# A change to a kernel

A Trainium2 kernel in raw Bass. Each change is traced through the code before it is run; then its result is given, and at the end why.

## The inputs

From the reference program:

~~~python
D_MODEL = 1024
BATCH = 1
SEQ = 1024
DEPTH = 1
GRID_W = 64
CTX_LEN = 256
HEAD_DIM = 64
A_HEADS = 8
A_KV_HEADS = 2
A_WINDOW = 128
A_BLOCK = 128
B_HEADS = 8
NA_MAX_KH = 8
NA_KW = 16
NA_ROW_BLOCK = 2
A_WIDTH = A_HEADS * HEAD_DIM
A_KV_WIDTH = A_KV_HEADS * HEAD_DIM
B_WIDTH = B_HEADS * HEAD_DIM
MIX_WIDTH = A_WIDTH + B_WIDTH
IN_COLS = A_WIDTH + 2 * A_KV_WIDTH + 3 * B_WIDTH
FFN_HIDDEN = -(-8 * D_MODEL // (3 * 256)) * 256
N_MOD = 6
ROPE_BASE = 10000.0
EPS = 1e-6
CHUNK = 64
N_MIXERS = 4
GLA_HEADS = 4
GLA_DK = (D_MODEL // 2) // GLA_HEADS
GLA_DV = D_MODEL // GLA_HEADS
GLA_GATE_RANK = 16
GLA_TAU = 16.0
GLA_IN = 2 * GLA_HEADS * GLA_DK + 2 * GLA_HEADS * GLA_DV + GLA_GATE_RANK
POOL_WINDOWS = (2, 4, 8, 16)
POOL_GROUPS = len(POOL_WINDOWS)
POOL_GW = D_MODEL // POOL_GROUPS
SSD_DINNER = 2 * D_MODEL
SSD_HEADDIM = 64
SSD_HEADS = SSD_DINNER // SSD_HEADDIM
SSD_GROUPS = 4
SSD_HPG = SSD_HEADS // SSD_GROUPS
SSD_STATE = 128
SSD_CONV = 4
SB_HEADS = 16
def setup_inputs(seed=0):
    out = dict(first_inputs(seed))
    for name, value in second_inputs(seed + 1).items():
        if name != "x":
            out[name + "_2"] = value
    return out
def setup_inputs(seed=0):
    import zlib
    import numpy as np
    out = dict(_drawn_inputs(seed))
    spreads = {}
    factors = {'norm1_g': 3.813,
     'qn_a': 8.0,
     'kn_a': 8.0,
     'sink_a': 8.0,
     'qn_b': 8.0,
     'kn_b': 8.0,
     'rpb_b': 8.0,
     'on_a': 3.027,
     'on_b': 3.03,
     'ffn_norm_w_2': 4.519,
     'final_norm_w_2': 2.851,
     'gla_norm_w_2': 5.305,
     'ffn_conv_b_2': 4.504}
    for name, (base, spread) in spreads.items():
        noise = np.random.default_rng([zlib.crc32(name.encode()), seed]).standard_normal(out[name].shape)
        drawn = base * np.exp(spread * noise) if base else spread * noise
        out[name] = __import__('jax').numpy.asarray(drawn.astype(out[name].dtype))
    for name, factor in factors.items():
        out[name] = (out[name] * factor).astype(out[name].dtype)
    return out
~~~

## The kernel

This version passes the check below. Parts that the changes do not touch are left out, as marked.

~~~python
from contextlib import ExitStack
import numpy as np
import concourse.bass as bass
from concourse import mybir
F = mybir.dt.float32
R = mybir.dt.float32r
BF = mybir.dt.bfloat16
ALU = mybir.AluOpType
ACT = mybir.ActivationFunctionType
AX = mybir.AxisListType.X
KB = 1024
BIG = 1.0e30
C_ID, C_ONE, C_BLK, C_PERM, C_SUF, C_DV, C_ML, C_MR = [128 * i for i in range(8)]
C_IND = 1024
C_EPS = 1026
C_N = 1032
V_BMOD, V_N1, V_QA, V_KA, V_QB, V_KB, V_ONA, V_ONB = 0, 48, 56, 57, 58, 59, 60, 64
V_N2, V_MIX, V_FFN, V_FIN, V_GLN, V_CW, V_CB = 68, 76, 84, 92, 100, 108, 240
V_N = 288
M_MOD, M_CMOD, M_G1, M_GC, M_QA, M_QB, M_G2, M_RAW = 0, 48, 64, 72, 80, 81, 82, 96
M_N = 144
DNG = [5, 5, 4, 4, 4]
NPM = 6
NH = 22
# ... lines 25 to 28 left out
    def ffn(gu, dn):
        out, h = [], 0
        order = ffn_order()
        for kind, a in order:
            if kind == "gu":
                out += [(gu + "g", a), (gu + "u", a)]
            else:
                out += [(dn, a * 8 + m) for m in range(8)]
        return out
# ... lines 38 to 43 left out
def ffn_order():
    order, done, start = [], 0, 0
    for g, n in enumerate(DNG):
        while done < min(start + n + 1, NH):
            order.append(("gu", done))
            done += 1
        order.append(("dn", g))
        start += n
    return order
def sqrt_table():
    return lambda e: e.preload_act_table_set("sqrt_and_others")
def activation(*a, **k):
    return lambda e: e.activation(*a, **k)
def matmul(*a, **k):
    return lambda e: e.matmul(*a, **k)
def memset(*a, **k):
    return lambda e: e.memset(*a, **k)
def reciprocal(*a, **k):
    return lambda e: e.reciprocal(*a, **k)
def scalar_tensor_tensor(*a, **k):
    return lambda e: e.scalar_tensor_tensor(*a, **k)
def tensor_copy(*a, **k):
    return lambda e: e.tensor_copy(*a, **k)
def tensor_reduce(*a, **k):
    return lambda e: e.tensor_reduce(*a, **k)
def tensor_scalar(*a, **k):
    return lambda e: e.tensor_scalar(*a, **k)
def tensor_tensor(*a, **k):
    return lambda e: e.tensor_tensor(*a, **k)
def tensor_tensor_reduce(*a, **k):
    return lambda e: e.tensor_tensor_reduce(*a, **k)
def transpose(*a, **k):
    return lambda e: e.transpose(*a, **k)
def build(nc, T, out):
    B0 = 16512
    names = {}
    def at(name, off, shape, dt):
        return nc.alloc_sbuf_tensor_at(name, shape, dt, offset=off)
    o = B0
    cst = at("cst", o, [128, C_N], F); o += C_N * 4
    vec = at("vec", o, [128, V_N], F); o += V_N * 4
    mv = at("mv", o, [128, M_N], F); o += M_N * 4
    idb = at("idb", o, [128, 128], BF); o += 256
    mlb = at("mlb", o, [128, 128], BF); o += 256
    mrb = at("mrb", o, [128, 128], BF); o += 256
    snk = at("snk", o, [128, 16], F); o += 64
    csl = at("csl", o, [128, 16], F); o += 64
    nmx = at("nmx", o, [128, 32], F); o += 128
    den = at("den", o, [128, 32], F); o += 128
    rdn = at("rdn", o, [128, 32], F); o += 128
    oss = at("oss", o, [128, 16], F); o += 64
    ors = at("ors", o, [128, 16], F); o += 64
    ege = at("ege", o, [128, 4, 16], F); o += 256
    dsn = at("dsn", o, [128, 32], F); o += 128
    o = (o + 31) // 32 * 32
    A_RAW, A_W = o, o + 12 * KB
# ... lines 100 to 102 left out
    AH = o
    hh = at("hh", o, [128, 8, 1024], R); o += 32 * KB
    hl = at("hl", o, [128, 8, 1024], R); o += 32 * KB
    U = o
    with ExitStack() as ctx:
        sem = lambda n: ctx.enter_context(nc.semaphore(n))
        S = [ctx.enter_context(nc.psum_tensor(f"S{i}", [128, 1024], F)) for i in range(3)]
        M = [ctx.enter_context(nc.psum_tensor(f"M{i}", [128, 512], F)) for i in range(2)]
        class Queue:
            def __init__(self, name):
                self.name, self.sem, self.n, self.items, self.seen = name, sem("s_" + name), 0, [], {}
            def wait(self, *toks):
                for s, v in toks:
                    if self.seen.get(s.name, 0) < v:
                        self.seen[s.name] = v
                        self.items.append(lambda e, s=s, v=v: e.wait_ge(s, v))
            def run(self, f, *toks):
                self.wait(*toks)
                self.items.append(f)
            def op(self, f, *toks):
                self.wait(*toks)
                self.n += 1
                self.items.append(lambda e: f(e).then_inc(self.sem, 1))
                return (self.sem, self.n)
        pe, act, dve, pool, sp = (Queue(n) for n in ("pe", "act", "dve", "pool", "sp"))
        def load(s, n, dst, src, *toks):
            sp.run(lambda e: e.dma_start(dst, src).then_inc(s, 16), *toks)
            return (s, 16 * n)
        class Ring:
            def __init__(self, n):
                self.n, self.i, self.readers, self.held = n, 0, [()] * n, None
            def take(self):
                if self.i % self.n == self.held:
                    self.i += 1
                k = self.i % self.n
                self.i += 1
                return k, self.readers[k]
        slots = Ring(3)
        mslot = Ring(2)
# ... lines 142 to 147 left out
        def src_of(kind, m):
            if kind == "mod":
                return T["w_mod0"][m], 1024
            if kind in ("d1", "d2"):
                g = m // 8
                k0, k = sum(DNG[:g]), DNG[g]
                return T["w_" + kind][m % 8][:, 128 * k0:128 * (k0 + k)], 128 * k
            return T["w_" + kind][m], 1024
        def load_slab():
            i = cur["load"]
            if i >= (len(plan) if raw_gate else NPM + 18):
                return
            cur["load"] += 1
            src, n = src_of(*plan[i])
            j = i % 3
            loaded[i] = load(s_raw[j], i // 3 + 1, raw[:, j, 0:n], src, *(raw_free[i - 3] if i >= 3 else ()), *raw_gate)
# ... lines 164 to 182 left out
        def split_ahead():
            while cur["split"] < min(at_slab["done"] + 2, at_slab["hold"]):
                split_slab()
        def next_slab(kind):
            i = at_slab["i"]
            at_slab["i"] += 1
            assert plan[i][0] == kind, (plan[i], kind)
            return split[i]
        def slab_done(w_i, tok):
            w_free[w_i] = (tok,)
            at_slab["done"] += 1
            split_ahead()
        class Product:
            def __init__(self, kind, kt, mm, hi, lo, toks, ctx_act=None):
                self.k_, self.w_i, wt = next_slab(kind)
                self.kt, self.mm, self.hi, self.lo, self.toks, self.cx = kt, mm, hi, lo, toks, ctx_act
                self.j, free = slots.take()
                pe.wait(*wt, *free)
                if ctx_act is not None:
                    self.jc, cfree = mslot.take()
                    pe.wait(*cfree)
            def step(self, k, count=False):
                kt, mm, j = self.kt, self.mm, self.j
                pe.wait(*self.toks[k])
                wk, vk = wh[:, self.k_, k, 0:mm], wl[:, self.k_, k, 0:mm]
                for n, (w, x) in enumerate(((wk, self.hi), (wk, self.lo), (vk, self.hi))):
# ... lines 209 to 220 left out
                return (pe.sem, pe.n)
        def gemm(kind, kt, mm, hi, lo, toks, fill=(), done=None, ctx_act=None):
            p = Product(kind, kt, mm, hi, lo, toks, ctx_act)
            fill = list(fill)
            for k in range(kt):
                t = p.step(k, done is not None)
                if done is not None:
                    done.append(t)
                if fill:
                    f = fill.pop(0)
                    if f is not None:
                        f()
            return (p.j, p.tok) if ctx_act is None else (p.j, p.jc, p.tok)
        def gemm_pair(kinds, mms, hi, lo, toks, ctx_act=None, fill=()):
            a = Product(kinds[0], 8, mms[0], hi, lo, toks, ctx_act)
            b = Product(kinds[1], 8, mms[1], hi, lo, toks, ctx_act)
# ... lines 237 to 247 left out
            return (a.j, a.tok), (b.j, b.tok)
        def all_of(toks):
            return tuple(x for t in toks for x in t)
        s_c = sem("s_c")
# ... lines 252 to 254 left out
        ID = cst[:, C_ID:C_ID + 128]
        EPS = cst[:, C_EPS:C_EPS + 1]
        hch = at("hch", U, [128, 8, 256], R)
        hcl = at("hcl", U + 8 * KB, [128, 8, 256], R)
        P_QB, P_KA, P_KB, P_V = U, U + 16 * KB, U + 21 * KB, U + 41 * KB
        P_QA, P_CS = U + 66 * KB, U + 82 * KB
        P_SQ, P_RS, P_RP, P_VT = U + 90 * KB, U + 95 * KB, U + 100 * KB, U + 100 * KB
# ... lines 262 to 279 left out
        def mt_load(n):
            t_mt[n] = load(s_mt[n % 4], n // 4 + 1, mtl[:, n % 4, :], T["w_modT"][n], *mt_done.get(n - 4, ()))
# ... lines 282 to 294 left out
        t_msk = act.op(activation(mrb[:, :], cst[:, C_MR:C_MR + 128], ACT.Copy))
# ... lines 296 to 299 left out
        def mt_sum(n):
            for i in range(2):
                c = (M_RAW, M_CMOD)[i] + NPM + n
                t = dve.op(tensor_tensor_reduce(mjk[:, :], mtl[:, n % 4, :], crow[:, i, :], 1.0, 0.0,
                           ALU.mult, ALU.add, mv[:, c:c + 1]), t_mt[n], t_crs, (dve.sem, dve.n))
            mt_done[n] = (t,)
# ... lines 306 to 327 left out
        slots.readers[j] = mslot.readers[jc] = (t,)
# ... lines 329 to 348 left out
        def xr(k, eng):
            t_xr[k] = eng.op(tensor_tensor(xw[:, k, :], xw[:, k, :], rs[:, :], ALU.mult), t_rs, t_xw[k])
# ... lines 351 to 367 left out
        mslot.readers[jm] = (t1, t2)
# ... lines 369 to 418 left out
        def stage1(u):
# ... lines 420 to 446 left out
            w = 1280 if cx else 1024
            t = act.op(activation(sq[:, 0:w], dst[:, 0:w], ACT.Square), st[u], *free_sq[0])
            pe.wait(t)
            blk = cst[:, C_BLK:C_BLK + 128]
            pe.run(matmul(S[j][:, 0:512], blk, sq[:, 0:512], start=True, stop=True))
            f = matmul(S[j][:, 512:1024], blk, sq[:, 512:1024], start=True, stop=True)
            if cx:
                pe.run(f)
                t = pe.op(matmul(M[jc][:, 0:256], blk, sq[:, 1024:1280], start=True, stop=True))
            else:
                t = pe.op(f)
            free_sq[0] = (t,)
            w = 1280 if cx else 1024
            tt = act.op(activation(rs[:, 0:1024], S[j][:, :], ACT.Ln, bias=EPS), t, *st.get("rs_free", ()))
            slots.readers[j] = (tt,)
            if cx:
                tt = act.op(activation(rs[:, 1024:1280], M[jc][:, 0:256], ACT.Ln, bias=EPS))
                mslot.readers[jc] = (tt,)
            tt = act.op(activation(rs[:, 0:w], rs[:, 0:w], ACT.Exp, scale=-0.5), tt)
            tt = dve.op(scalar_tensor_tensor(dst[:, 0:w], dst[:, 0:w], g, rs[:, 0:w], ALU.mult, ALU.mult), tt, t_qg, st[u])
            st["rs_free"] = (tt,)
            st[u, "n"] = tt
            t_ready[u] = (tt,)
        def stage2(u):
            kind, dst, g, rope = units[u]
            if not rope:
                return
            j, free = slots.take()
            pe.wait(st[u, "n"], *free)
            pm = cst[:, C_PERM:C_PERM + 128]
            pe.run(matmul(S[j][:, 0:512], pm, dst[:, 0:512], start=True, stop=True))
            t = pe.op(matmul(S[j][:, 512:1024], pm, dst[:, 512:1024], start=True, stop=True))
            ta = dve.op(tensor_tensor(rp[:, :], S[j][:, :], cs[:, 1, :], ALU.mult), t, t_cs, *free_rp[0], *free_vt[0])
            slots.readers[j] = (ta,)
            tb = pool.op(tensor_tensor(dst[:, 0:1024], dst[:, 0:1024], cs[:, 0, :], ALU.mult), t, t_cs, st[u, "n"])
            tb = pool.op(tensor_tensor(dst[:, 0:1024], dst[:, 0:1024], rp[:, :], ALU.add), ta, tb)
            free_rp[0] = (tb,)
            t_ready[u] = (tb,)
        nu = len(units)
        for s in range(nu):
            fill = [None] * 8
            if s >= 3:
                fill[0] = lambda: stage2(s - 3)
            if s >= 2:
                fill[3] = lambda: stage1(s - 1)
            if s == 2:
                stage1(0)
            stage0(s, fill)
        stage2(nu - 3)
        stage1(nu - 1)
        stage2(nu - 2)
        stage2(nu - 1)
        pp = at("pp", AH, [128, 3, 896], F)
        pth = at("pth", AH + 11 * KB, [128, 2, 7, 128], R)
        ptl = at("ptl", AH + 18 * KB, [128, 2, 7, 128], R)
        qs = at("qs", AH + 25 * KB, [128, 2, 1024], R)
        qx = at("qx", AH + 33 * KB, [128, 1024], R)
        kh = at("kh", AH + 41 * KB, [128, 2, 1280], R)
        kl = at("kl", AH + 51 * KB, [128, 2, 1280], R)
        osq = at("osq", AH + 37 * KB, [128, 512], F)
        ohl = at("ohl", AH + 61 * KB, [128, 2, 4, 64], F)
        vh = at("vh", U + 98 * KB, [128, 2, 10, 128], R)
        bt = at("bt", A_RAW, [128, 2, 1472], F)
        cb = at("cb", A_W, [128, 1024], F)
        mr = at("mr", A_W + 4 * KB, [128, 3, 1024], F)
        oa = at("oa", P_CS, [128, 8, 512], F)
        ob = at("ob", P_QA, [128, 8, 512], F)
        p1 = (st[nu - 1], *st["rs_free"], *free_sq[0], *free_vt[0], *free_rp[0])
        t_cb = load(sem("s_cb"), 1, cb[:, :], T["c_row"].to_broadcast([128, 1024]), *p1)
        t_sk = load(sem("s_sk"), 1, snk[:, 0:8], T["sink"].to_broadcast([128, 8]))
        t_cbs = act.op(activation(cb[:, :], cb[:, :], ACT.Silu), t_cb)
        t_snk = act.op(activation(snk[:, 8:16], snk[:, 0:8], ACT.Copy, scale=-1.0), t_sk)
        s_mr = [sem(f"s_mr{i}") for i in range(3)]
        mr_free, t_mods = {}, []
        def mod_load(n):
            if n < 32:
                st["mr", n] = load(s_mr[n % 3], n // 3 + 1, mr[:, n % 3, :], T["w_modT"][16 - NPM + n], *p1,
                                   *mr_free.get(n - 3, ()))
        def mod_col(n):
            r = mr[:, n % 3, :]
            t = pool.op(tensor_tensor(r, r, cb[:, :], ALU.mult), st["mr", n], t_cbs)
            return t
        def mod_sum(n, t):
            r = mr[:, n % 3, :]
            t = act.op(activation(r, r, ACT.Copy, accum_out=mv[:, M_RAW + 16 + n:M_RAW + 17 + n]), t)
            mr_free[n] = (t,)
            t_mods.append(t)
            mod_load(n + 3)
        s_bt = [sem("s_bt0"), sem("s_bt1")]
        bt_free, t_bt = {}, {}
        def bias_table(h):
            t_bt[h] = load(s_bt[h % 2], h // 2 + 1, bt[:, h % 2, :], T["bias"][h], *p1, *bt_free.get(h - 2, ()))
        def bias_neg(h):
            t_bt[h] = act.op(activation(bt[:, h % 2, :], bt[:, h % 2, :], ACT.Copy, scale=-1.0), t_bt[h])
        heads = []
        for p in range(4):
# ... lines 543 to 547 left out
        bcol = [6 * 64, 4 * 64, 896, 896, 896, 896, 2 * 64, 0]
        items = []
        for n, (kind, h, p) in enumerate(heads):
            for b in range(8):
                if kind == "a":
                    b0, b1 = max(b - 1, 0), min(b + 1, 7)
                    items.append((n, kind, h, p, b, 128 * b0, 128 * (b1 - b0 + 1)))
                else:
                    items.append((n, kind, h, p, b, start[b], size[b]))
        srd, ptr, pring, ptring = Ring(2), Ring(2), Ring(3), Ring(2)
        srd.readers = [slots.readers[0], slots.readers[1]]
        banks = [S[2][:, 0:512], S[2][:, 512:1024]]
        ptr.readers = [slots.readers[2], slots.readers[2]]
        o_free = [mslot.readers[0], mslot.readers[1]]
        it = {}
        q_rd, v_rd, t_qk, t_vh = {}, {}, {}, {}
        s_hd = [sem("s_hd0"), sem("s_hd1")]
        n_hd = [0, 0]
        def halves(n):
            return slice(64 * (n % 2), 64 * (n % 2) + 64), slice(64 - 64 * (n % 2), 128 - 64 * (n % 2))
        def prep_head(n):
            kind, h, p = heads[n]
            z = n % 2
            own, other = halves(n)
            src, u = (qa[:, p, :], 10 + p) if p < 4 else (qb[:, p - 4, :], 10 + p)
            free = q_rd.get(z, ())
            first = n < 2
            ta = act.op(activation(qs[own, z, :], src[own, :], ACT.Copy), *t_ready[u], *p1, *free)
            lo = dve if first else pool
            tb = lo.op(tensor_tensor(qx[own, :], src[own, :], qs[own, z, :].bitcast(F), ALU.subtract),
                       ta, *t_ready[u], *p1, *free, (pool.sem, pool.n))
            n_hd[z] += 1
            t = load(s_hd[z], n_hd[z], qs[other, z, :].bitcast(F), qx[own, :].bitcast(F), tb)
            if n < 2 or kind == "b":
                k, u = (ka[:, :], 0) if kind == "a" else (kb[:, p - 4, :], p - 3)
                ta = act.op(activation(kh[own, z, :], k[own, :], ACT.Copy), *t_ready[u], *p1, *free)
                tb = lo.op(tensor_tensor(kl[own, z, :], k[own, :], kh[own, z, :].bitcast(F), ALU.subtract),
                           ta, *t_ready[u], *p1, *free, (pool.sem, pool.n))
                load(s_hd[z], n_hd[z] + 1, kh[other, z, :].bitcast(F), kh[own, z, :].bitcast(F), ta)
                n_hd[z] += 2
                t = load(s_hd[z], n_hd[z], kl[other, z, :].bitcast(F), kl[own, z, :].bitcast(F), tb)
            t_qk[n] = (t, tb)
            if not first:
                pool.wait(tb)
        def keep_warm(n):
            bk, free = ptr.take()
            pe.wait(t_msk, *free)
            for _ in range(n):
                t = pe.op(matmul(banks[bk], idb[:, :], mlb[:, :].unsqueeze(1).to_broadcast([128, 4, 128]), start=True, stop=True))
            ptr.readers[bk] = (t,)
        def prep_v(n):
            z = n % 2
            c = 64 * n if n < 2 else 128 + 64 * (n - 8)
            u = 5 if n < 2 else 6 + (n - 8) // 2
            free = v_rd.get(z, ())
            v = vv[:, :, c:c + 64]
            h_, l_ = vh[:, z, :, 0:64], vh[:, z, :, 64:128]
            ta = act.op(activation(h_, v, ACT.Copy), *t_ready[u], *p1, *free)
            tb = pool.op(tensor_tensor(l_, v, h_.bitcast(F), ALU.subtract), ta, *t_ready[u], *p1, *free)
            t_vh[z, n >= 8] = (ta, tb)
        def qk(i):
            n, kind, h, p, b, k0, L = items[i]
            s_, free = srd.take()
            D = S[s_]
            z = n % 2
            Q = qs[:, z, 128 * b:128 * b + 128]
            pe.wait(*t_qk[n], t_msk, *free)
            w = 256 + L
            parts = [(0, 256, 1024, None)]
            n1 = min(256, L)
            if kind == "a":
                m = (256, mlb) if b > 0 else (384, mrb)
                parts.append((256, 256 + n1, k0, m))
                if L > 256:
                    parts.append((512, w, k0 + 256, (512, mrb)))
            else:
                parts += [(256, 512, k0, None), (512, w, k0 + 256, None)]
            for c0, c1, kc, m in parts:
                for x, K in enumerate((kh, kl)):
# ... lines 627 to 629 left out
                    else:
                        pe.run(f)
                if m is not None:
                    f = matmul(D[:, m[0]:m[0] + 128], idb[:, :], m[1][:, :], start=False, stop=True)
                    if c1 == w:
                        t = pe.op(f)
                    else:
                        pe.run(f)
            q_rd[z] = (t,)
            col = b + 8 * (n % 4)
            nm = nmx[:, col:col + 1]
            old = it.get(("col", col), ())
            if kind == "a":
                t = dve.op(tensor_reduce(nm, D[:, 0:w], AX, ALU.min), t, *old)
                t = dve.op(tensor_scalar(nm, nm, snk[:, 8 + h:9 + h], None, ALU.min), t, t_snk)
            else:
                bc = bcol[b]
                t = dve.op(tensor_reduce(nm, D[:, 0:256], AX, ALU.min), t, *old)
                t = dve.op(tensor_tensor_reduce(D[:, 256:w], D[:, 256:w], bt[:, h % 2, bc:bc + L], 1.0, nm,
                           ALU.add, ALU.min, nm), t, t_bt[h])
                bt_free[h] = (t,)
            it[i] = (s_, w, t, col, old)
        def ex(i):
            s_, w, t, col, old = it[i]
            D, nm = S[s_], nmx[:, col:col + 1]
            pk, pfree = pring.take()
            t = act.op(activation(pp[:, pk, 0:w], D[:, 0:w], ACT.Exp, bias=nm, scale=-1.0,
                       accum_out=den[:, col:col + 1]), t, *pfree, *old)
            srd.readers[s_] = (t,)
            it[i] = (pk, t)
        def tr(i):
            n, kind, h, p, b, k0, L = items[i]
            pk, t = it[i]
            pe.wait(t)
            nt = (256 + L + 127) // 128
            tk, tfree = ptring.take()
            toks = []
            for half in range(2):
                tiles = list(range(4 * half, min(4 * half + 4, nt)))
                if not tiles:
                    continue
                bk, free = ptr.take()
                pe.wait(*free)
                for x in tiles:
                    f = transpose(banks[bk][:, 128 * (x - 4 * half):128 * (x - 4 * half) + 128],
                                  pp[:, pk, 128 * x:128 * x + 128], ID)
                    if x == tiles[-1]:
                        tp = pe.op(f)
                    else:
                        pe.run(f)
                pring.readers[pk] = (tp,)
                src = banks[bk][:, 0:128 * len(tiles)]
                H, Lo = (y[:, tk, 4 * half:4 * half + len(tiles), :].rearrange("p a b -> p (a b)") for y in (pth, ptl))
                ta = act.op(activation(H, src, ACT.Copy), tp, *tfree)
                tb = dve.op(tensor_tensor(Lo, src, H.bitcast(F), ALU.subtract), tp, ta, *tfree)
                toks += [ta, tb]
                ptr.readers[bk] = (ta, tb)
            it[i, "t"] = (tk, toks, nt)
        def av(i):
            n, kind, h, p, b, k0, L = items[i]
            tk, toks, nt = it[i, "t"]
            ok = b // 4
            pe.wait(*toks)
            if b % 4 == 0:
                pe.wait(*o_free[ok], *t_vh[n % 2, kind == "b"])
            tiles = [8, 9] + [k0 // 128 + x for x in range(nt - 2)]
            O = M[ok][:, 128 * (b % 4):128 * (b % 4) + 128]
            for x, v in enumerate(tiles):
                V = vh[:, n % 2, v, :]
                pe.run(matmul(O, pth[:, tk, x, :], V, start=x == 0, stop=False))
                f = matmul(O, ptl[:, tk, x, :], V, start=False, stop=x == nt - 1)
                if x == nt - 1:
                    t = pe.op(f)
                else:
                    pe.run(f)
            ptring.readers[tk] = (t,)
            v_rd[n % 2] = (t,)
            if b % 4 == 3:
                late.append(lambda: normalise(n, kind, h, b, ok, t, it[i][1]))
        late = []
        def normalise(n, kind, h, b, ok, t, te):
            c = 8 * (n % 4) + 4 * ok
            dst = (oa if kind == "a" else ob)[:, 4 * ok:4 * ok + 4, 64 * h:64 * h + 64]
            dc = den[:, c:c + 4]
            if kind == "a":
                te = act.op(activation(dsn[:, c:c + 4], nmx[:, c:c + 4], ACT.Exp, bias=snk[:, h:h + 1]), te, t_sk)
                te = dve.op(tensor_tensor(dc, dc, dsn[:, c:c + 4], ALU.add), te)
            r = dve.op(reciprocal(rdn[:, c:c + 4], dc), te)
            R4 = rdn[:, c:c + 4].unsqueeze(2).to_broadcast([128, 4, 64])
            O4 = M[ok][:, :].rearrange("p (a b) -> p a b", b=128)
            ta = dve.op(tensor_tensor(dst, O4[:, :, 0:64], R4, ALU.mult), t, r, *p1)
            tb = dve.op(tensor_tensor(ohl[:, ok, :, :], O4[:, :, 64:128], R4, ALU.mult), *it.get(("ohl", ok), ()))
            o_free[ok] = (tb,)
            tb = pool.op(tensor_tensor(dst, dst, ohl[:, ok, :, :], ALU.add), ta, tb)
            it["ohl", ok] = (tb,)
            for x in range(4):
                it["col", c + x] = (r,)
            it[kind, "o"] = tb
        def out_square(n, b):
            c = 8 * n + b
            st["osq"] = act.op(activation(osq[:, :], (oa, ob)[n][:, b, :], ACT.Square, accum_out=oss[:, c:c + 1]),
                               it["ab"[n], "o"], *st.get("osq_t", ()), *p1)
            st["osq_t"] = (st["osq"],)
        def out_scale(n, b, eng):
            buf, c = (oa, ob)[n][:, b, :], 8 * n + b
            t_on[n, b] = eng.op(tensor_scalar(buf, buf, ors[:, c:c + 1], None, ALU.mult), st["or", n])
        def out_ln(n):
            o8 = slice(8 * n, 8 * n + 8)
            st["ln", n] = act.op(activation(ors[:, o8], oss[:, o8], ACT.Ln, bias=EPS, scale=1.0 / 512), st["osq"])
        def out_exp(n):
            o8 = slice(8 * n, 8 * n + 8)
            st["or", n] = act.op(activation(ors[:, o8], ors[:, o8], ACT.Exp, scale=-0.5), st["ln", n])
        t_on = {}
        t_pz = dve.op(memset(pp[:, :, 832:896], 0.0), *p1)
        pe.wait(t_pz)
        bias_table(0)
        bias_table(1)
        for n in range(3):
            mod_load(n)
        prep_head(0)
        prep_head(1)
        prep_v(0)
        prep_v(1)
        NI = len(items)
        keep_warm(60)
        for i in range(NI + 2):
            if i < NI:
                n, kind, h, p, b = items[i][:5]
                if kind == "b" and b == 0:
                    bias_neg(h)
                qk(i)
                if b == 7 and kind == "b" and h + 2 < 8:
                    bias_table(h + 2)
                if b == 1 and 1 <= n < 15:
                    prep_head(n + 1)
                if b == 4 and 7 <= n < 15:
                    prep_v(n + 1)
            if late:
                late.pop(0)()
            if 1 <= i < 4:
                keep_warm(8)
            if 1 <= i <= NI:
                tr(i - 1)
            if i < NI:
                ex(i)
            if i >= 2:
                av(i - 2)
            if i % 4 == 1 and i < 128:
                t_mc = mod_col(i // 4)
            if i % 4 == 3 and i < 128:
                mod_sum(i // 4, t_mc)
            if 68 <= i < 76:
                out_square(0, i - 68)
            if i == 76:
                out_ln(0)
                out_exp(0)
            if i % 4 == 3 and 79 <= i < 111:
                out_scale(0, (i - 79) // 4, pool)
            if i == NI - 1:
                raw_gate.extend(bt_free[6] + bt_free[7])
                for _ in range(3):
                    load_slab()
            if i == NI:
                for b in range(4):
                    out_square(1, b)
        late.pop(0)()
        for b in range(4, 8):
            out_square(1, b)
        out_ln(1)
        w_gate.extend([t_mods[-1], t_cbs])
        at_slab["hold"] = len(plan)
        split_ahead()
        t = dve.op(tensor_tensor(mv[:, M_MOD + 16:M_MOD + 48], mv[:, M_RAW + 16:M_RAW + 48],
                   vec[:, V_BMOD + 16:V_BMOD + 48], ALU.add), t_mods[-1])
        t_mod = dve.op(scalar_tensor_tensor(mv[:, M_G2:M_G2 + 8], mv[:, M_MOD + 32:M_MOD + 40], 1.0,
                       vec[:, V_N2:V_N2 + 8], ALU.add, ALU.mult), t)
        xt = at("xt", U, [128, 8, 1024], F)
        x2 = at("x2", U + 32 * KB, [128, 1024], F)
        sqt = at("sqt", U + 36 * KB, [128, 2, 1024], F)
        rs2 = at("rs2", U + 44 * KB, [128, 1024], F)
        tt_ = at("tt_", U + 48 * KB, [128, 3, 1024], F)
        s_xt = [sem(f"s_xt{i}") for i in range(8)]
        att_done = (it["b", "o"], (pe.sem, pe.n))
        t_xt = [(load(s_xt[k], 1, xt[:, k, :], T["xT"][k][:, 0:1024], *att_done),) for k in range(8)]
        slots.readers = [srd.readers[0], srd.readers[1], ptr.readers[0] + ptr.readers[1]]
        mslot.readers = [o_free[0], o_free[1]]
        t_h = [()] * 8
        def turn(k):
            n, f_ = k // 4, k % 4
            buf, g = (oa, ob)[n], vec[:, V_ONA + k:V_ONA + k + 1]
            for half in range(2):
                j, free = mslot.take()
                pe.wait(*free)
                for b in range(4):
                    pe.wait(t_on[n, 4 * half + b])
                    f = transpose(M[j][:, 128 * b:128 * b + 128], buf[:, 4 * half + b, 128 * f_:128 * f_ + 128], ID)
                    if b == 3:
                        t = pe.op(f)
                    else:
                        pe.run(f)
                r = slice(512 * half, 512 * half + 512)
                ta = act.op(activation(hh[:, k, r], M[j][:, :], ACT.Copy, scale=g), t, *att_done, st["osq"])
                tb = dve.op(scalar_tensor_tensor(hl[:, k, r], M[j][:, :], g, hh[:, k, r].bitcast(F),
                            ALU.mult, ALU.subtract), ta, *att_done)
                mslot.readers[j] = (ta, tb)
                t_h[k] += (ta, tb)
        turn(0)
        out_exp(1)
        for b in range(8):
            out_scale(1, b, pool if b % 2 else dve)
        turn(1)
        turn(2)
        sqr = Ring(2)
        x2s = {"tok": (), "free": ()}
        def square(k, tok, X):
            a, free = sqr.take()
            if k == 6:
                act.run(sqrt_table())
            t = act.op(activation(sqt[:, a, :], X[:, k, :], ACT.Square), *tok, *free, *x2s.get("ovl", ()))
            if k == 0:
                t = pool.op(tensor_copy(x2[:, :], sqt[:, a, :]), t, *x2s["free"])
            elif k < 7:
                t = pool.op(tensor_tensor(x2[:, :], x2[:, :], sqt[:, a, :], ALU.add), t, *x2s["tok"])
            else:
                x2s["last"] = (a, t)
            sqr.readers[a] = (t,)
            if k < 7:
                x2s["tok"] = (t,)
        def rstd(dst, free_dst=()):
            j, free = slots.take()
            one = cst[:, C_ONE:C_ONE + 128]
            a, t7 = x2s["last"]
            pe.wait(*free, *x2s["tok"])
            for c in (0, 512):
                pe.run(matmul(S[j][:, c:c + 512], one, x2[:, c:c + 512], start=True, stop=False))
            t = [pe.op(matmul(S[j][:, c:c + 512], one, sqt[:, a, c:c + 512], start=False, stop=True), t7)
                 for c in (0, 512)]
            x2s["free"] = sqr.readers[a] = (t[1],)
            for i, c in enumerate((0, 512)):
                r = dst[:, c:c + 512]
                t[i] = act.op(activation(r, S[j][:, c:c + 512], ACT.Sqrt, bias=EPS), t[i], *free_dst)
                slots.readers[j] = (t[i],)
                t[i] = dve.op(reciprocal(r, r), t[i])
            return t[1]
        ttr = Ring(3)
        def normed(G, SH, toks):
            t_rs = rstd(rs2)
            out_, ys = [], {}
            def first(k):
                a, free = ttr.take()
                y = tt_[:, a, :]
                t = dve.op(scalar_tensor_tensor(y, xt[:, k, :], G[:, k:k + 1], rs2[:, :], ALU.mult, ALU.mult),
                           t_rs, *toks[k], *free)
                s = None if SH is None else SH[:, k:k + 1]
                if s is not None and k % 2:
                    t = act.op(activation(y, y, ACT.Identity, bias=s), t)
                if s is None or k % 2:
                    ta = act.op(activation(hh[:, k, :], y, ACT.Copy), t)
                else:
                    ta = act.op(activation(hh[:, k, :], y, ACT.Identity, bias=s), t)
                ys[k] = (a, y, s, ta)
            first(0)
            for k in range(8):
                if k < 7:
                    first(k + 1)
                a, y, s, ta = ys[k]
                h = hh[:, k, :].bitcast(F)
                if s is None or k % 2:
                    tb = (pool if k % 2 else dve).op(tensor_tensor(hl[:, k, :], y, h, ALU.subtract), ta)
                else:
                    tb = dve.op(scalar_tensor_tensor(hl[:, k, :], y, s, h, ALU.add, ALU.subtract), ta)
                ttr.readers[a] = (tb,)
                out_.append((ta, tb))
            return out_
        fin = None
        def residual(k, j, t, gate, sq_last):
            f = (scalar_tensor_tensor(xt[:, k, :], S[j][:, :], gate, xt[:, k, :], ALU.mult, ALU.add)) \
                if gate is not None else (tensor_tensor(xt[:, k, :], S[j][:, :], xt[:, k, :], ALU.add))
            t = dve.op(f, t, t_mod, *t_xt[k])
            slots.readers[j] = (t,)
            t_xt[k] = (t,)
            if sq_last:
                square(k, (t,), xt)
                if fin is not None and k < 7:
                    t_xt[k] = (act.op(activation(xt[:, k, :], xt[:, k, :], ACT.Copy,
                                                 scale=vec[:, V_FIN + k:V_FIN + k + 1]), (act.sem, act.n), t),)
        x2s["ovl"] = att_done
        x2s["free"] = att_done
        pair = gemm_pair(("out", "out"), (128, 128), hh, hl, t_h,
                         fill=[lambda k=k: turn(k) for k in range(3, 8)] + [lambda: None] * 3)
        for m in range(8):
            j, t = pair[m] if m < 2 else gemm("out", 8, 128, hh, hl, t_h)
            residual(m, j, t, mv[:, M_MOD + 16 + m:M_MOD + 17 + m], True)
        fh = at("fh", U + 60 * KB, [128, 6, 1024], R)
        fl = at("fl", U + 84 * KB, [128, 6, 1024], R)
# ... lines 925 to 928 left out
        def emit_hidden(j_, y, ty, r, ring_k):
            q = j_ % 6
            ta = dve.op(tensor_copy(fh[:, q, :], y), ty, *hid_free.get(j_ - 6, ()))
            tb = pool.op(tensor_tensor(fl[:, q, :], y, fh[:, q, :].bitcast(F), ALU.subtract), ty, ta)
            hid[j_] = (ta, tb)
            return tb
        def down(kind, g, gate, final):
            k0, n = sum(DNG[:g]), DNG[g]
            for m in range(8):
# ... lines 938 to 940 left out
                for k in range(n):
                    q = (k0 + k) % 6
                    pe.wait(*hid[k0 + k])
                    for i_, (w, x) in enumerate(((wh, fh), (wh, fl), (wl, fh))):
                        stt, en = k == 0 and i_ == 0, k == n - 1 and i_ == 2
# ... lines 946 to 959 left out
        sgr.readers = prr.readers = None
        sgr.readers, prr.readers = [all_of(t_h)] * 2, [all_of(t_h)] * 2
        x2s["ovl"] = ()
        for kind, a in ffn_order():
# ... lines 964 to 980 left out
        ttr.readers = [prr.readers[0] + prr.readers[1] + sgr.readers[0] + sgr.readers[1]] * 3
# ... lines 982 to 1004 left out
        slots.readers[j] = (t_glr,)
        jg, gfree = mslot.take()
        jd, dfree = slots.take()
        slots.held = jd
        Z, Dm = S[jd][:, 0:512], S[jd][:, 512:1024]
        dec = {"z": dfree, "d": dfree, "g": ffn_done, "gd": []}
        def decay_a(i):
            t = pe.op(matmul(Z, glr[0:17, 128 * i:128 * i + 128], wg2[0:17, :], start=True, stop=True),
                      t_glr, t_w2, *dec["z"])
            g = ge[:, 0, :]
            ta = act.op(activation(g, Z, ACT.Abs), t, *dec["g"])
            ta = act.op(activation(g, g, ACT.Exp, scale=-1.0), ta)
            ta = act.op(activation(g, g, ACT.Ln, bias=1.0), ta)
            tb = dve.op(scalar_tensor_tensor(gz[:, 0, :], Z, 0.0, g, ALU.min, ALU.subtract), ta, t, *dec["g"])
            dec["z"] = dec["t"] = (tb,)
# ... lines 1020 to 1033 left out
        def decay(i):
            return [None, lambda: decay_a(i), None, None, None, None, lambda: decay_b(i)]
# ... lines 1036 to 1074 left out
        kvr.readers = [mslot.readers[0], mslot.readers[1]]
# ... lines 1076 to 1117 left out
        def scan_step(h, c):
            kv(h, c)
            if len(lag) > 2:
                oo()
        def head_squares(h, t):
            for d in range(2):
                ta = act.op(activation(gsq[:, d, :], go_[:, h % 2, d, :], ACT.Square), t, *free_gsq[0])
            st["hs"] = pool.op(tensor_tensor(gsq[:, 0, :], gsq[:, 0, :], gsq[:, 1, :], ALU.add), ta)
        def head_norm(h):
# ... lines 1127 to 1134 left out
            O = vo[:, h, :, :].rearrange("p a b -> p (a b)")
# ... lines 1136 to 1141 left out
        def scan_fill(x):
            if not 0 <= x <= 9:
                return ()
            h, half = x // 2, x % 2
            steps = [lambda c=c: scan_step(h, 8 * half + c) for c in range(8)] if x < 8 else \
                [lambda: (oo() if lag else None)] * 3 + [None] * 5
            if half == 1 and h > 0:
                inner = steps[3]
                steps[3] = lambda: ((inner() if inner else None), head_norm(h - 1))
            return steps
# ... lines 1152 to 1184 left out
        ttr.readers = [all_of(t_h)] * 3
# ... lines 1186 to 1191 left out
        sqr.readers = [x2s["tok"] + x2s["free"]]
        t_z = [dve.op(memset(ub[:, i, 0:2], 0.0), *t, *x2s["tok"]) for i in range(2)]
        ubr = Ring(2)
        ubr.readers = [(t_z[1],), (t_z[1],)]
        tring = {0: all_of(t_h), 1: all_of(t_h)}
        hid_free = {}
        def conv(j, t, buf, which, n):
            a, free = ubr.take()
            x = buf[:, 0, :]
            t0 = act.op(activation(ub[:, a, 2:1026], S[j][:, :], ACT.Copy), t, *free)
            w = [vec[:, V_CW + 44 * i + n:V_CW + 44 * i + n + 1] for i in range(3)]
            t1 = act.op(activation(x, S[j][:, :], ACT.Identity, scale=w[2], bias=vec[:, V_CB + n:V_CB + n + 1]),
                        *tring[which])
            slots.readers[j] = (t1,)
            t2 = dve.op(scalar_tensor_tensor(x, ub[:, a, 1:1025], w[1], x, ALU.mult, ALU.add), t0, t1)
            t3 = dve.op(scalar_tensor_tensor(x, ub[:, a, 0:1024], w[0], x, ALU.mult, ALU.add), t2)
            ubr.readers[a] = (t3,)
            return t3
        fin = []
        for kind, a in ffn_order():
# ... lines 1212 to 1237 left out
        for k, ta in fin:
# ... lines 1239 to 1243 left out
        def _(e):
            for f in pe.items:
                f(e)
        @block.scalar
        def _(e):
            for f in act.items:
                f(e)
        @block.vector
        def _(e):
            for f in dve.items:
                f(e)
        @block.gpsimd
        def _(e):
            for f in pool.items:
                f(e)
        @block.sync
        def _(e):
            for f in sp.items:
                f(e)
# ... lines 1263 to 1286 left out
    dc = np.zeros((128, 23, 64), int)
    ok = np.zeros((128, 23, 64), bool)
# ... lines 1289 to 1304 left out
def cols(v):
    return np.ascontiguousarray(v).reshape(-1, 128).T
def slabs(w):
    k, m = w.shape
    return np.ascontiguousarray(w.reshape(k // 128, 128, m // 128, 128).transpose(2, 1, 0, 3)).reshape(m // 128, 128, k)
def layout(i):
    f = np.float32
    A = {}
    cst, cs = constants()
# ... lines 1314 to 1348 left out
    dr, dc, ok = bias_index()
# ... lines 1350 to 1362 left out
def kernel(**inputs):
# ... lines 1364 to 1367 left out
    T = {}
    for name, a in arrays.items():
        T[name] = nc.dram_tensor(f"in_{name}", a.shape, mybir.dt.from_np(a.dtype), kind="ExternalInput").ap()
    T["spill"] = nc.dram_tensor("spill", (8, 128, 1024), F).ap()
    out = nc.dram_tensor("out_0", (8, 128, 1024), F, kind="ExternalOutput").ap()
# ... lines 1373 to 1377 left out
~~~

## The check

Each version is built for the chip and then run in the instruction-level simulator with its race detector on. The run must end, and the outputs must be finite and agree with the reference within bounds. A version can fail by a data race, a semaphore race, a deadlock, NaN or inf, wrong values, a read of memory that it has not written, or a refusal by the build. The simulator fills memory that was never written with NaN and refuses most reads of bytes that still belong to an earlier tile. The race detector takes semaphore waits and drains, with what follows from them, as order. Queue order serves between TensorE's matmuls and transposes, except in the row-tile case below; on another engine it does not order a compute instruction's write after an earlier compute instruction's read, whatever the distance. It also counts as data races, when nothing orders them, two engines on one PSUM bank and 32-partition quadrant, reads included; two matmuls from different row tiles of one tiling mode into one bank and quadrant; and two Pool instructions in which different Q7 cores both read or both write the same 16 partitions, the cores being counted from each operand's start partition. A wait on an engine's compute instruction covers its earlier compute instructions. Most reads of SBUF or PSUM bytes last written under another tensor's name are refused, padding included.

## Change 1, to the kernel above

~~~diff
--- before.py
+++ after.py
@@ -50,8 +50,8 @@
         order.append(("dn", g))
         start += n
     return order
-def sqrt_table():
-    return lambda e: e.preload_act_table_set("sqrt_and_others")
+def ln_table():
+    return lambda e: e.preload_act_table_set("natural_log")
 def activation(*a, **k):
     return lambda e: e.activation(*a, **k)
 def matmul(*a, **k):
@@ -497,14 +497,14 @@
         stage2(nu - 2)
         stage2(nu - 1)
         pp = at("pp", AH, [128, 3, 896], F)
-        pth = at("pth", AH + 11 * KB, [128, 2, 7, 128], R)
-        ptl = at("ptl", AH + 18 * KB, [128, 2, 7, 128], R)
+        pt = at("pt", AH + 11 * KB, [128, 2, 2, 7, 128], R)
         qs = at("qs", AH + 25 * KB, [128, 2, 1024], R)
         qx = at("qx", AH + 33 * KB, [128, 1024], R)
         kh = at("kh", AH + 41 * KB, [128, 2, 1280], R)
         kl = at("kl", AH + 51 * KB, [128, 2, 1280], R)
         osq = at("osq", AH + 37 * KB, [128, 512], F)
-        ohl = at("ohl", AH + 61 * KB, [128, 2, 4, 64], F)
+        ii = at("ii", AH + 39 * KB, [128, 64], F)
+        ot = at("ot", AH + 61 * KB, [128, 2, 256], F)
         vh = at("vh", U + 98 * KB, [128, 2, 10, 128], R)
         bt = at("bt", A_RAW, [128, 2, 1472], F)
         cb = at("cb", A_W, [128, 1024], F)
@@ -558,7 +558,8 @@
         srd.readers = [slots.readers[0], slots.readers[1]]
         banks = [S[2][:, 0:512], S[2][:, 512:1024]]
         ptr.readers = [slots.readers[2], slots.readers[2]]
-        o_free = [mslot.readers[0], mslot.readers[1]]
+        oring, otr = Ring(2), Ring(2)
+        oring.readers = [mslot.readers[0], mslot.readers[1]]
         it = {}
         q_rd, v_rd, t_qk, t_vh = {}, {}, {}, {}
         s_hd = [sem("s_hd0"), sem("s_hd1")]
@@ -611,7 +612,9 @@
             D = S[s_]
             z = n % 2
             Q = qs[:, z, 128 * b:128 * b + 128]
-            pe.wait(*t_qk[n], t_msk, *free)
+            pe.wait(*free)
+            tj = join(i - 3, s_) if i >= 3 else None
+            pe.wait(*t_qk[n], t_msk)
             w = 256 + L
             parts = [(0, 256, 1024, None)]
             n1 = min(256, L)
@@ -649,13 +652,14 @@
                            ALU.add, ALU.min, nm), t, t_bt[h])
                 bt_free[h] = (t,)
             it[i] = (s_, w, t, col, old)
+            it[i, "j"] = (take_out(i - 3, s_, tj),) if i >= 3 else ()
         def ex(i):
             s_, w, t, col, old = it[i]
             D, nm = S[s_], nmx[:, col:col + 1]
             pk, pfree = pring.take()
             t = act.op(activation(pp[:, pk, 0:w], D[:, 0:w], ACT.Exp, bias=nm, scale=-1.0,
                        accum_out=den[:, col:col + 1]), t, *pfree, *old)
-            srd.readers[s_] = (t,)
+            srd.readers[s_] = (t, *it[i, "j"])
             it[i] = (pk, t)
         def tr(i):
             n, kind, h, p, b, k0, L = items[i]
@@ -679,7 +683,7 @@
                         pe.run(f)
                 pring.readers[pk] = (tp,)
                 src = banks[bk][:, 0:128 * len(tiles)]
-                H, Lo = (y[:, tk, 4 * half:4 * half + len(tiles), :].rearrange("p a b -> p (a b)") for y in (pth, ptl))
+                H, Lo = (pt[:, tk, y, 4 * half:4 * half + len(tiles), :].rearrange("p a b -> p (a b)") for y in (0, 1))
                 ta = act.op(activation(H, src, ACT.Copy), tp, *tfree)
                 tb = dve.op(tensor_tensor(Lo, src, H.bitcast(F), ALU.subtract), tp, ta, *tfree)
                 toks += [ta, tb]
@@ -688,43 +692,46 @@
         def av(i):
             n, kind, h, p, b, k0, L = items[i]
             tk, toks, nt = it[i, "t"]
-            ok = b // 4
-            pe.wait(*toks)
-            if b % 4 == 0:
-                pe.wait(*o_free[ok], *t_vh[n % 2, kind == "b"])
+            ok, free = oring.take()
+            pe.wait(*toks, *free, *t_vh[n % 2, kind == "b"])
             tiles = [8, 9] + [k0 // 128 + x for x in range(nt - 2)]
-            O = M[ok][:, 128 * (b % 4):128 * (b % 4) + 128]
             for x, v in enumerate(tiles):
-                V = vh[:, n % 2, v, :]
-                pe.run(matmul(O, pth[:, tk, x, :], V, start=x == 0, stop=False))
-                f = matmul(O, ptl[:, tk, x, :], V, start=False, stop=x == nt - 1)
+                f = matmul(M[ok][:, 0:256], vh[:, n % 2, v, :], pt[:, tk, :, x, :], start=x == 0, stop=x == nt - 1)
                 if x == nt - 1:
                     t = pe.op(f)
                 else:
                     pe.run(f)
             ptring.readers[tk] = (t,)
             v_rd[n % 2] = (t,)
+            o_, ofree = otr.take()
+            t = act.op(activation(ot[:, o_, :], M[ok][:, 0:256], ACT.Copy), t, *ofree, *p1)
+            oring.readers[ok] = (t,)
+            it[i, "o"] = (o_, t)
+        def join(i, s_):
+            o_, t = it[i, "o"]
+            pe.wait(t, t_ii)
+            pe.run(matmul(S[s_][:, 960:1024], ot[:, o_, 0:128], ii[:, :], start=True, stop=False))
+            t = pe.op(matmul(S[s_][:, 960:1024], ot[:, o_, 128:256], ii[:, :], start=False, stop=True))
+            otr.readers[o_] = (t,)
+            return t
+        def take_out(i, s_, t):
+            n, kind, h, p, b, k0, L = items[i]
+            buf = oa if kind == "a" else ob
+            t = dve.op(tensor_copy(buf[:, b, 64 * h:64 * h + 64], S[s_][:, 960:1024]), t, *p1)
             if b % 4 == 3:
-                late.append(lambda: normalise(n, kind, h, b, ok, t, it[i][1]))
-        late = []
-        def normalise(n, kind, h, b, ok, t, te):
-            c = 8 * (n % 4) + 4 * ok
-            dst = (oa if kind == "a" else ob)[:, 4 * ok:4 * ok + 4, 64 * h:64 * h + 64]
-            dc = den[:, c:c + 4]
-            if kind == "a":
-                te = act.op(activation(dsn[:, c:c + 4], nmx[:, c:c + 4], ACT.Exp, bias=snk[:, h:h + 1]), te, t_sk)
-                te = dve.op(tensor_tensor(dc, dc, dsn[:, c:c + 4], ALU.add), te)
-            r = dve.op(reciprocal(rdn[:, c:c + 4], dc), te)
-            R4 = rdn[:, c:c + 4].unsqueeze(2).to_broadcast([128, 4, 64])
-            O4 = M[ok][:, :].rearrange("p (a b) -> p a b", b=128)
-            ta = dve.op(tensor_tensor(dst, O4[:, :, 0:64], R4, ALU.mult), t, r, *p1)
-            tb = dve.op(tensor_tensor(ohl[:, ok, :, :], O4[:, :, 64:128], R4, ALU.mult), *it.get(("ohl", ok), ()))
-            o_free[ok] = (tb,)
-            tb = pool.op(tensor_tensor(dst, dst, ohl[:, ok, :, :], ALU.add), ta, tb)
-            it["ohl", ok] = (tb,)
-            for x in range(4):
-                it["col", c + x] = (r,)
-            it[kind, "o"] = tb
+                c = 8 * (n % 4) + b - 3
+                dst, dc, te = buf[:, b - 3:b + 1, 64 * h:64 * h + 64], den[:, c:c + 4], it[i][1]
+                if kind == "a":
+                    te = act.op(activation(dsn[:, c:c + 4], nmx[:, c:c + 4], ACT.Exp, bias=snk[:, h:h + 1]), te, t_sk)
+                    te = dve.op(tensor_tensor(dc, dc, dsn[:, c:c + 4], ALU.add), te)
+                r = dve.op(reciprocal(rdn[:, c:c + 4], dc), te, *it.get(("rdn", c), ()))
+                R4 = rdn[:, c:c + 4].unsqueeze(2).to_broadcast([128, 4, 64])
+                to = pool.op(tensor_tensor(dst, dst, R4, ALU.mult), t, r)
+                it["rdn", c] = (to,)
+                for x in range(4):
+                    it["col", c + x] = (r,)
+                it[kind, "o"] = to
+            return t
         def out_square(n, b):
             c = 8 * n + b
             st["osq"] = act.op(activation(osq[:, :], (oa, ob)[n][:, b, :], ACT.Square, accum_out=oss[:, c:c + 1]),
@@ -740,6 +747,7 @@
             o8 = slice(8 * n, 8 * n + 8)
             st["or", n] = act.op(activation(ors[:, o8], ors[:, o8], ACT.Exp, scale=-0.5), st["ln", n])
         t_on = {}
+        t_ii = dve.op(tensor_tensor(ii[:, :], cst[:, C_ID:C_ID + 64], cst[:, C_ID + 64:C_ID + 128], ALU.add), *p1)
         t_pz = dve.op(memset(pp[:, :, 832:896], 0.0), *p1)
         pe.wait(t_pz)
         bias_table(0)
@@ -752,7 +760,7 @@
         prep_v(1)
         NI = len(items)
         keep_warm(60)
-        for i in range(NI + 2):
+        for i in range(NI + 3):
             if i < NI:
                 n, kind, h, p, b = items[i][:5]
                 if kind == "b" and b == 0:
@@ -764,15 +772,17 @@
                     prep_head(n + 1)
                 if b == 4 and 7 <= n < 15:
                     prep_v(n + 1)
-            if late:
-                late.pop(0)()
+            if i >= NI:
+                z, free = srd.take()
+                pe.wait(*free)
+                srd.readers[z] = (take_out(i - 3, z, join(i - 3, z)),)
             if 1 <= i < 4:
                 keep_warm(8)
             if 1 <= i <= NI:
                 tr(i - 1)
             if i < NI:
                 ex(i)
-            if i >= 2:
+            if 2 <= i < NI + 2:
                 av(i - 2)
             if i % 4 == 1 and i < 128:
                 t_mc = mod_col(i // 4)
@@ -792,7 +802,6 @@
             if i == NI:
                 for b in range(4):
                     out_square(1, b)
-        late.pop(0)()
         for b in range(4, 8):
             out_square(1, b)
         out_ln(1)
@@ -812,7 +821,7 @@
         att_done = (it["b", "o"], (pe.sem, pe.n))
         t_xt = [(load(s_xt[k], 1, xt[:, k, :], T["xT"][k][:, 0:1024], *att_done),) for k in range(8)]
         slots.readers = [srd.readers[0], srd.readers[1], ptr.readers[0] + ptr.readers[1]]
-        mslot.readers = [o_free[0], o_free[1]]
+        mslot.readers = [oring.readers[0], oring.readers[1]]
         t_h = [()] * 8
         def turn(k):
             n, f_ = k // 4, k % 4
@@ -844,7 +853,7 @@
         def square(k, tok, X):
             a, free = sqr.take()
             if k == 6:
-                act.run(sqrt_table())
+                act.run(ln_table())
             t = act.op(activation(sqt[:, a, :], X[:, k, :], ACT.Square), *tok, *free, *x2s.get("ovl", ()))
             if k == 0:
                 t = pool.op(tensor_copy(x2[:, :], sqt[:, a, :]), t, *x2s["free"])
@@ -866,11 +875,9 @@
                  for c in (0, 512)]
             x2s["free"] = sqr.readers[a] = (t[1],)
             for i, c in enumerate((0, 512)):
-                r = dst[:, c:c + 512]
-                t[i] = act.op(activation(r, S[j][:, c:c + 512], ACT.Sqrt, bias=EPS), t[i], *free_dst)
-                slots.readers[j] = (t[i],)
-                t[i] = dve.op(reciprocal(r, r), t[i])
-            return t[1]
+                t[i] = act.op(activation(dst[:, c:c + 512], S[j][:, c:c + 512], ACT.Ln, bias=EPS), t[i], *free_dst)
+            slots.readers[j] = (t[1],)
+            return act.op(activation(dst[:, :], dst[:, :], ACT.Exp, scale=-0.5), t[1])
         ttr = Ring(3)
         def normed(G, SH, toks):
             t_rs = rstd(rs2)
~~~

### Trace

1. Hunks in order.
- `sqrt_table` becomes `ln_table`, preloading "natural_log".
- `pth`, `ptl`, `ohl` go. New: `pt` [128,2,2,7,128] R at AH+11K, `ii` [128,64] F at AH+39K, `ot` [128,2,256] F at AH+61K.
- `o_free` becomes rings `oring` (M[0], M[1]) and `otr` (slots of `ot`).
- `qk` calls `join(i-3, s_)` before the score matmuls and `take_out` after the reduce.
- `ex` adds the `take_out` token to `srd.readers[s_]`.
- `tr` writes `pt[:, tk, y, ...]`.
- `av` swaps operands into `M[ok][:, 0:256]` and copies to `ot` on ACT. `join` writes `S[s_][:, 960:1024]`. `take_out` replaces `normalise`.
- `t_ii` builds `ii`.
- The loop runs to NI+3 with tail joins, and `late` goes.
- `mslot.readers` comes from `oring`.
- `rstd` uses Ln then Exp.

2. Space. `pt` holds 2·2·7·128·4 = 14336 B, AH+11K to AH+25K, and ends where `qs` starts. `osq` is 2048 B, 37K to 39K. `ii` takes 256 B from 39K, below `kh` at 41K. `ot` takes 2048 B, 61K to 63K, after `kl` ends at 51K+10K and inside `hl`. First writes over the old `hh`/`hl` bytes: `t_ii` and the `ot` copy both carry `*p1`. Each is written under its own name before TensorE reads it, through `pe.wait(t, t_ii)`.

3. Arithmetic. `lhsT = vh[:, z, v, :]` is [keys, Vhi 64 | Vlo 64]. The moving operand `pt[:, tk, :, x, :]` is [keys, 2, 128], 256 columns, with a later step of 896 elements inside the partition. The output has partitions (Vhi d, Vlo d) and columns (Phi q, Plo q), 1 KiB inside one bank. `ii[p, c] = ID[p, c] + ID[p, 64+c]` is 1 at p=c and p=64+c. `join` forms out[q, c] = ot[c, q] + ot[64+c, q] for each column half and accumulates both, so all four products are summed. `R4` then divides by `den`. The value matches the old path. `start=x == 0` opens the only group in M[ok].

4. Does the join disturb the score group? Columns 960:1024 lie in the second bank of S[s_]. `pp` is 896 wide, so w ≤ 896 and the score columns stay below 960. The join finishes its group before the score matmuls in TensorE program order. The Trainium skill, PSUM — Partial Sum Buffer, states that `first_mm` clears bits and not data, so the joined values survive a later `start=True` in that bank. The score matmul's own flags are in left-out lines (627 to 629). A matmul without `start` would also overwrite there, because the join has just cleared those bits.

5. Does `take_out` read the bank while TensorE writes it? Its copy waits on `tj` and `p1` only, but it sits on the DVE queue after the `tensor_reduce`, which waits on the last score token `t`. That wait blocks the queue, so TensorE's writes to S[s_] are complete. The next write to this slot, at `qk(i+2)`, has `pe.wait(*free)` with `free = (t_exp, it[i,"j"])`. That closes the TensorE side.

6. Does `take_out` read the bank while ACT reads it? In `qk` the order is `it[i] = (s_, w, t, col, old)` with `t` the reduce token, then `take_out(i - 3, s_, tj)` issues `tensor_copy(..., S[s_][:, 960:1024])` on DVE, one count later. In `ex(i)` the Exp reads `D[:, 0:w]` and waits on `t, *pfree, *old`. `t` precedes the copy, `pfree` is a TensorE token from `tr(i-3)`, and `old` is a reciprocal of four heads earlier. `it[i, "j"]` goes only into `srd.readers`, not into the Exp's waits.

7. Trip i=3, with numbers. n=0, kind "a", b=3, b0=2, b1=4, L=384, w=640, s_=1. The Exp reads S[1] columns 0:640, which covers the second bank (512:640) on all 128 partitions. The copy reads S[1] columns 960:1024, the same bank and all four quadrants. A direct order is absent, so an indirect one has to come from earlier ACT instructions.

8. The indirect path. The loop body runs `qk(i)`, then `tr(i - 1)`, then `ex(i)`. On DVE the order is reduce(3), copy, then the `tb` subtracts of `tr(2)`. On ACT it is the `ta` copies of `tr(2)`, then the Exp. Each `ta` waits on `tp` and `tfree`, both TensorE tokens. Within `tr(2)` TensorE waits on `t` (the Exp of item 2) and on `ptr.take()` readers. For item 2, w=640 and nt=5, so both halves run and take the two banks in turn. Their readers are tokens from `keep_warm` or from `tr(1)`, all issued before the copy. The subtracts of `tr(2)` follow the copy on DVE, but neither TensorE nor ACT waits on them before the Exp: half 1 takes the other bank, and `av(1)` comes after `ex(3)` and waits on the `tr(1)` tokens. At i=3 `take_out(0)` has b=0, so its `b % 4 == 3` branch adds nothing.

9. The branch does not help elsewhere either. At i=6, item 3, ACT's `dsn` Exp waits on `te` and `t_sk`, an ACT token and a DMA. DVE's add waits on ACT, which orders DVE after ACT's earlier work and not the next Exp after the copy. So Exp(i) and the copy are unordered for every trip from i=3 with w > 512. Edge blocks of kind "a" (b=0, b=7) have w=512 and escape. The Trainium skill, PSUM — Partial Sum Buffer, says a ScalarE read and a VectorE read of one bank and quadrant collide even on disjoint columns, and the detector counts this pair as a data race.

10. Rings of `av`. M[ok] is reused by `av(i+2)` after `free`, the ACT copy. The `ot` slot of item j is rewritten in `av(j+2)` at trip j+4, and `join(j)` has set `otr.readers` at trip j+3. `join(i-3)` needs `it[i-3, "o"]`, set at trip i-1. All tokens point backwards in program order, which leaves no cycle.

11. Tail. At i=NI, NI+1 and NI+2 the joins serve items 125, 126 and 127, each behind `pe.wait(*free)`. At i=NI `out_square(1, 0..3)` needs head 15, b=3, which is item 123, taken out at trip 126. For kind "a" the last item, 63, is taken out at trip 66, before `out_square(0, ...)` at 68. `rdn` reuse is guarded by `it["rdn", c]`. `turn` overwrites `ot` and `ii` under `hh`/`hl` after `att_done`, whose TensorE count includes the last join.

12. `rstd`. exp(-0.5·ln(S+eps)) equals 1/sqrt(S+eps). The Exp waits on `t[1]`, which covers `t[0]`, and `slots.readers[j]` holds `t[1]`. The Trainium skill does not say whether a set named "natural_log" exists, and it names only `natural_log_exp_and_others` for ln. A refusal over that name, over the three-dimensional float32r moving operand or over the fp32 join stays possible, but nothing printed shows one.

13. Weighing. The values, space and ring reuse close. The unordered DVE copy and ACT Exp on the second bank of S[s_] follow from printed lines and hold on every schedule, first at i=3. A build refusal would come earlier but is only possible. The forecast is a PSUM bank conflict reported as a data race.

Verdict before the run: it fails with a data race (chance of passing: 6 in 100).

### Result

The version failed with a data race.

~~~text
PsumBankConflict: PSUM bank conflict (core 0): Activation READ(S1) and the earlier DVE READ(S1) both use PSUM bank 3, partitions 0-31, and nothing orders them: the earlier instruction is DVE instruction #142 and engine Activation is only synchronized with DVE instructions through #141.
Prior Instruction I-16950 : DVE TensorCopy out=[dt.float32@oa_99_set:[[4096, 128], [1, 64]]] in=[dt.float32@S1_set+960:[[1024, 128], [1, 64]]]  update:S[s_dve]++1
Current Instruction I-14282 : ACT Activation wait:S[s_dve]>=121 out=[dt.float32@pp_86_set:[[2688, 128], [1, 640]], dt.float32@den_58_set+3:[[32, 128], [1, 1]]] in=[dt.float32@S1_set:[[1024, 128], [1, 640]], dt.float32@nmx_57_set+3:[[32, 128], [1, 1]], -1, 0] func=ActivationFunctionType.Exp  update:S[s_act]++1
~~~

## Trying a fix

Steps 6 to 9 found this. DVE instruction #142 is the `tensor_copy` of `take_out`, reading S1 from column 960; Activation's Exp of 640 columns is synchronized only through #141. The Exp must wait for that copy's token, `it[i, "j"]`. Tail joins have no Exp, so `ex` alone needs it.

~~~diff
--- before.py
+++ after.py
@@ -659,5 +659,5 @@
             pk, pfree = pring.take()
             t = act.op(activation(pp[:, pk, 0:w], D[:, 0:w], ACT.Exp, bias=nm, scale=-1.0,
-                       accum_out=den[:, col:col + 1]), t, *pfree, *old)
+                       accum_out=den[:, col:col + 1]), t, *pfree, *old, *it[i, "j"])
             srd.readers[s_] = (t, *it[i, "j"])
             it[i] = (pk, t)
~~~

The added DVE count orders each Exp after the copy in its bank, and TensorE already waits for both before reusing the slot. The copy needs only the join, which needs the `ot` copy queued on ACT one trip earlier, so no cycle forms. No space or count changes. A later fault could still be hidden in the tail, or in the Ln and Exp of `rstd` with its left-out users; the printed lines show none, so passing is likely. Chance of passing: 87 in 100.

The patched version passed the check.

The pass confirms that waiting for the copy's token closes the race and that no fault behind it stops the check; the patched version was not run on a chip. It cures the fault and keeps the whole change. The forecast's "The copy needs only the join" is false: the copy also queues on DVE behind the reduce of `qk(i)`. Lost is any overlap of Exp and copy, also where w=512 and no bank is shared; a wait only for w > 512 would keep that.

## Why change 1 failed

The Trainium skill, PSUM — Partial Sum Buffer, gives the rule: two engines on one bank and quadrant collide, reads and disjoint columns included. A chip can be harmed too when the reads overlap in time: the same page reports status 1004 and wrong data for colliding readers (not run for this kernel). In the original kernel every DVE access to `D` came at or before `t`, so the Exp's wait on `t` covered them all.

The trace in hindsight. Steps 6 to 8 decided it.

Step 6 says "`t` the reduce token" and step 8 says "reduce(3), copy". For kind "a", `t` belongs to the `tensor_scalar` with `snk`, and the DVE order is reduce, `tensor_scalar`, copy. Step 8 also says that the readers of the two banks in `tr(2)` were "all issued before the copy". At i=3 half 1 takes the bank of that trip's `keep_warm(8)`, which the code issues after `qk(3)` and so after the copy. Its matmuls wait on `t_msk` and the `tr(1)` tokens, not on the copy, so the finding is unaffected.

Step 4 rested on left-out matmul flags, and step 11 took NI=128 from the partly left-out `heads`.

Step 12's doubts are settled for the build: "natural_log", the three-dimensional moving operand and the fp32 join were accepted. The patched version keeps them and agrees with the reference in the simulator.

To carry over. When a change parks a second result in spare columns of a PSUM bank that another engine reads or writes, check that the two engines' accesses to a shared quadrant are ordered, one way or the other. A wait on a stored token does not cover an instruction added behind that token, and disjoint columns do not protect it.
